# A change to a kernel

A Trainium2 kernel in Tile. Each change is traced through the code before it is run; then its result is given, and at the end why.

## The inputs

From the reference program:

~~~python
D_MODEL = 1024
BATCH = 1
SEQ = 512
DEPTH = 1
GRID_W = 64
CTX_LEN = 256
EPS = 1e-6
N_MOD = 6
SSD_EXPAND = 2
D_SSD = SSD_EXPAND * D_MODEL
SSD_HEADDIM = 64
SSD_HEADS = D_SSD // SSD_HEADDIM
SSD_GROUPS = 4
SSD_HPG = SSD_HEADS // SSD_GROUPS
SSD_STATE = 128
SSD_CONV = 3
SSD_CHUNK = 128
D_BC = SSD_GROUPS * SSD_STATE
D_XBC = D_SSD + 2 * D_BC
DT_MIN = 1e-3
DT_MAX = 1e-1
ATT_HEADS = 16
ATT_KV_HEADS = 4
ATT_GROUP = ATT_HEADS // ATT_KV_HEADS
ATT_HEADDIM = 64
WINDOW = 128
ATT_BLOCK = 128
D_Q = ATT_HEADS * ATT_HEADDIM
D_KV = ATT_KV_HEADS * ATT_HEADDIM
ROPE_BASE = 10000.0
D_FF = 2816
FFN_CONV = 3
N_BRANCH = 2
Z0 = 0
XBC0 = Z0 + D_SSD
DT0 = XBC0 + D_XBC
Q0 = DT0 + 2 * SSD_HEADS
K0 = Q0 + D_Q
V0 = K0 + D_KV
G0 = V0 + D_KV
D_IN = G0 + N_BRANCH * D_MODEL
DEPTH_2 = 4
N_MIXERS = 3
N_SGU_LAYERS = (DEPTH_2 + 2) // 3
N_RWKV_LAYERS = (DEPTH_2 + 1) // 3
N_MLA_LAYERS = DEPTH_2 // 3
RMS_EPS = 1e-6
SGU_WIDTH = 2 * D_MODEL
SGU_CHUNK = 128
SGU_GROUPS = 8
MLA_ROPE = 64
def setup_inputs(seed=0):
    out = dict(first_inputs(seed))
    for name, value in second_inputs(seed + 1).items():
        if name != "x":
            out[name + "_2"] = value
    return out
def setup_inputs(seed=0):
    import zlib
    import numpy as np
    out = dict(_drawn_inputs(seed))
    spreads = {}
    factors = {'ctx': 3.501,
     'b_mod': 4.769,
     'norm1_g': 3.985,
     'norm2_g': 3.273,
     'ssd_conv_b': 8.0,
     'ssd_d': 26.944,
     'ssd_norm_g': 6.044,
     'att_sink': 8.0,
     'ffn_conv_b': 8.0,
     'ctx_2': 4.617,
     'c_ctx_2': 2.815,
     'sgu_gain_2': 8.0,
     'sgu_b_s_2': 8.0,
     'rwkv_w_lora1_2': 4.47,
     'rwkv_w_lora2_2': 4.64,
     'rwkv_a0_2': 8.0,
     'rwkv_k_k_2': 8.0,
     'rwkv_k_a_2': 8.0,
     'rwkv_ln_gain_2': 8.0,
     'rwkv_ln_bias_2': 8.0,
     'mla_q_norm_2': 8.0,
     'mla_kv_norm_2': 8.0,
     'mla_w_uq_2': 3.778,
     'mla_qk_gain_q_2': 8.0,
     'mla_qk_gain_k_2': 8.0}
    for name, (base, spread) in spreads.items():
        noise = np.random.default_rng([zlib.crc32(name.encode()), seed]).standard_normal(out[name].shape)
        drawn = base * np.exp(spread * noise) if base else spread * noise
        out[name] = __import__('jax').numpy.asarray(drawn.astype(out[name].dtype))
    for name, factor in factors.items():
        out[name] = (out[name] * factor).astype(out[name].dtype)
    return out
~~~

## The kernel

This version passes the check below. Parts that the changes do not touch are left out, as marked.

~~~python
from contextlib import ExitStack
from itertools import chain
import numpy as np
import concourse.bass as bass
import concourse.tile as tile
from concourse import mybir
F32 = mybir.dt.float32
F32R = mybir.dt.float32r
BF16 = mybir.dt.bfloat16
AF = mybir.ActivationFunctionType
ALU = mybir.AluOpType
PSUM = bass.MemoryType.PSUM
DRAM = bass.MemoryType.DRAM
AX = mybir.AxisListType
P = 128
D = 1024
L = 512
LC = 256
# ... lines 19 to 25 left out
class Core:
    def __init__(self, ctx, tc, A):
        self.ctx, self.tc, self.nc, self.A = ctx, tc, tc.nc, A
        self.const = ctx.enter_context(tc.tile_pool(name="const", bufs=1))
        self.modp = ctx.enter_context(tc.tile_pool(name="modp", bufs=1))
        self.dram = ctx.enter_context(tc.tile_pool(name="dram", bufs=1, space=DRAM))
        self.sm = ctx.enter_context(tc.tile_pool(name="sm", bufs=2))
# ... lines 33 to 38 left out
        self.ident = self.const.tile([P, P], F32, name="ident")
        nc.sync.dma_start(self.ident, A["c_ident"])
# ... lines 41 to 49 left out
    def open_ps(self, ctx, g=4, m=4, w=0, side="left"):
        mk = lambda n, b: ctx.enter_context(self.tc.tile_pool(name=self.nm(n), bufs=b, space=PSUM, side=side))
        self.pg, self.pm = mk("pg", g), mk("pm", m)
        if w:
            self.pw = mk("pw", w)
    def nm(self, s):
        self.uid += 1
        return f"{s}_{self.uid}"
    def w(self, src, shape):
# ... lines 59 to 71 left out
        if i % 3 in self.pool_w:
            nc.gpsimd.tensor_tensor(lo, raw, hi.bitcast(F32), op=ALU.subtract)
        else:
            nc.vector.tensor_tensor(lo, raw, hi.bitcast(F32), op=ALU.subtract)
# ... lines 76 to 81 left out
    def split(self, hi, lo, src, k=0):
# ... lines 83 to 87 left out
        nc.vector.tensor_tensor(lo, src, hi.bitcast(F32), op=ALU.subtract)
    def mod(self, wsrc, bias, conds, outs, mul=1.0, add=0.0, gain=None):
# ... lines 90 to 101 left out
        for acc, out in zip(accs, outs):
            hi, lo = (self.mp.tile([P, D], F32R, tag="mraw", bufs=2, name=self.nm("mpart")) for _ in range(2))
            nc.scalar.activation(hi, acc, AF.Copy)
            nc.gpsimd.tensor_tensor(lo, acc, hi.bitcast(F32), op=ALU.subtract)
            row = self.dram.tile([1, D], F32, name=self.nm("mrow"))
            for half in range(2):
                sl = slice(half * L, half * L + L)
# ... lines 109 to 114 left out
            nc.vector.tensor_tensor(out, out, bias, op=ALU.add)
# ... lines 116 to 130 left out
    def mod_pe(self, pool, wsrc, bias, conds, outs, add=0.0, gain=None):
        nc = self.nc
        pv = [self.pg.tile([P, L], F32, tag="g", name=self.nm("pmv")) for _ in range(2)]
        for k2 in range(0, KD, 2):
# ... lines 135 to 139 left out
            for k in range(2):
                for w in (hi, lo):
                    for j in range(2):
                        nc.tensor.matmul(pv[j][0:4, :], conds[:, k2 + k, :], w[:, k, j * L:(j + 1) * L],
                                         start=k2 + k == 0 and w is hi, stop=k2 + k == KD - 1 and w is lo)
        row = pool.tile([P, D], F32, tag="mrow", bufs=2, name=self.nm("mrow"))
        pt = self.pg.tile([P, KD, 4], F32, tag="g", name=self.nm("pmt"))
        nc.vector.tensor_copy(row[0:4, 0:L], pv[0][0:4, :])
        nc.scalar.activation(row[0:4, L:D], pv[1][0:4, :], AF.Copy)
        for fb in range(KD):
            nc.tensor.transpose(pt[:, fb, :], row[0:4, fb * P:(fb + 1) * P], self.ident[0:4, 0:4])
        for c, out in enumerate(outs):
            nc.vector.scalar_tensor_tensor(out, pt[:, :, c], add, bias, op0=ALU.add, op1=ALU.add)
            nc.vector.tensor_tensor(out, pt[:, :, 2 + c], out, op=ALU.add)
            if gain is not None:
                nc.vector.tensor_tensor(out, out, gain, op=ALU.mult)
    def ss_add(self, acc, b, first, pool, scale=1.0, eng=None, tag="t1"):
        nc = self.nc
        if first:
            nc.scalar.activation(acc, b, AF.Square, scale=scale)
            return
        sq = pool.tile([P, b.shape[-1]], F32, tag=tag, bufs=2, name=self.nm("sq"))
        nc.scalar.activation(sq, b, AF.Square, scale=scale)
        (eng or nc.vector).tensor_tensor(acc, acc, sq, op=ALU.add)
# ... lines 164 to 169 left out
    def rms_rows(self, blocks, n, width, pool, eng=None):
        acc = pool.tile([P, n], F32, tag=f"t0{n}", bufs=1, name=self.nm("ssa"))
# ... lines 172 to 183 left out
    def rows(self, r, nt):
        nc = self.nc
        out = self.pm.tile([P, nt, P], F32, tag="m", name=self.nm("prs"))
        for j in range(nt):
            self.last_row = nc.tensor.transpose(out[:, j, :], r[:, j:j + 1].to_broadcast([P, P]), self.ident)
        return out.rearrange("p a b -> p (a b)")
    def norm_mod(self, blocks, n, s1, sh, pool, tag, keep=None, dst=None, rs=None):
        nc = self.nc
        if rs is None:
            rs = self.rms_rows(blocks, n, D, pool)
        out = []
        for fb in range(KD):
            t = pool.tile([P, n], F32, tag="t2", bufs=2, name=self.nm("nt"))
            nc.vector.scalar_tensor_tensor(t, blocks[fb], s1[:, fb:fb + 1], rs, op0=ALU.mult, op1=ALU.mult)
            if keep is not None:
                nc.scalar.activation(keep[fb], t, AF.Identity, bias=sh[:, fb:fb + 1])
# ... lines 200 to 205 left out
            nc.scalar.activation(hi, t, AF.Identity, bias=sh[:, fb:fb + 1])
            self.last_lo = nc.vector.scalar_tensor_tensor(lo, t, sh[:, fb:fb + 1], hi.bitcast(F32), op0=ALU.add, op1=ALU.subtract)
            out.append((hi, lo))
        return out
    def gemm(self, ps, w, X, f0, n0=0, n=None, fw=P, k0=0, first=True, last=True):
# ... lines 211 to 221 left out
def sgu_values(K, pool, X, nt, wv, fcs, vs, ssq, outer=(), nv=8):
    nc = K.nc
    for fc in fcs:
# ... lines 225 to 227 left out
        for ts in jobs:
            ps = {t: K.pg.tile([P, 256], F32, tag="g", name=K.nm("pv")) for t in ts}
# ... lines 230 to 234 left out
            for t in ts:
                nc.scalar.activation(vt[:, t, :], ps[t], AF.Gelu_apprx_tanh)
                junk = pool.tile([P, 256], F32, tag="junk", bufs=2, name=K.nm("junk"))
                nc.scalar.activation(junk, vt[:, t, :], AF.Square, accum_out=ssq[:, t, fc:fc + 1])
        vs.append(vt)
def sgu_rest(K, pool, x, n, X, vs, ssq, wuz, wout, gain, ws, bs, gate, done=None):
    nc = K.nc
    nt = n // P
    F = 2 * D
    ss = pool.tile([P, nt], F32, tag="ss", name=K.nm("ss"))
    nc.vector.reduce_sum(ss, ssq, axis=AX.X)
    rs = K.rs_small(ss, nt, F)
    for t in range(nt):
        for fc in range(8):
            nc.vector.tensor_scalar(vs[fc][:, t, :], vs[fc][:, t, :], rs[:, t:t + 1], None, op0=ALU.mult)
    S = []
# ... lines 251 to 289 left out
T = L + LC
CH = 64
NS = T // CH
class Rwkv:
    def __init__(self, K, ctx, W):
        self.K, self.W, self.c_h = K, W, ExitStack()
        nc, tc = K.nc, K.tc
        self.keep = keep = ctx.enter_context(tc.tile_pool(name="rk", bufs=1, side="right"))
        for n in ("mu", "w0", "a0", "k_k", "k_a", "ln_gain", "ln_bias", "r_k", "bones2", "rmask"):
# ... lines 299 to 308 left out
    def shift(self, pool, x, r, s1, sh, lat):
        K, nc = self.K, self.K.nc
        n, c0 = (L, LC + 2) if lat else (LC, 1)
        K.norm_mod(x, n, s1, sh, pool, "h", keep=[h[:, c0:c0 + n] for h in self.h], rs=K.rows(r, n // P))
        for i, (h, xx) in enumerate(zip(self.h, self.xx)):
            s = pool.tile([P, n], F32, tag="s" if lat else "t2", bufs=2, name=K.nm("sh"))
            (nc.vector if i % 2 else nc.gpsimd).tensor_tensor(s, h[:, c0 - 1:c0 - 1 + n], h[:, c0 + 1:c0 + 1 + n], op=ALU.add)
            nc.vector.scalar_tensor_tensor(xx[:, c0 - 1:c0 - 1 + n], s, 0.5, h[:, c0:c0 + n], op0=ALU.mult, op1=ALU.subtract)
    def run(self, ctx, ctx_shift, XD, xc_in, gates):
        K, W = self.K, self.W
# ... lines 319 to 321 left out
        FE = [[[dp.tile([P, NS, P], F32, name=f"fe{hp}_{d}{j}") for j in range(2)] for d in range(2)] for hp in range(8)]
        TD = [dp.tile([64, NS, 4, CH], F32, name=f"td{hp}") for hp in range(8)]
        RD = [dp.tile([P, T], F32, name=f"rd{hp}") for hp in range(8)]
        ZD = [dp.tile([P, T], F32, name=f"zd{hp}") for hp in range(8)]
        VT = [dp.tile([T, D], F32, name=f"vt{d}") for d in range(2)]
        XZ = [dp.tile([P, T + 1], F32, name=f"xz{k}") for k in range(KD)]
        gam = self.keep.tile([P, 16, NS], F32, name="gam")
        bon = self.keep.tile([P, 8, NS, 2], F32, name="bon")
        with ExitStack() as c1:
            xa = c1.enter_context(tc.tile_pool(name="rxa", bufs=1))
            K.open_w(c1, 2, 3)
            with ExitStack() as c2:
                K.open_ps(c2)
                X, lo1 = _rwkv_project(K, c2, xa, self.h, self.xx, ctx_shift, W, RD, XZ, VT)
# ... lines 336 to 338 left out
            K.pw = c_s.enter_context(tc.tile_pool(name="rpw", bufs=1, space=PSUM, side="right"))
            with ExitStack() as c2:
# ... lines 341 to 343 left out
                late = _rwkv_features(K, xa, pool, ri, X, W, lo1, RD, FE, TD, gam, bon, XZ, ZD)
        K.pool_w = (2,)
# ... lines 346 to 349 left out
        with ExitStack() as c2:
            pool0 = c2.enter_context(tc.tile_pool(name="rs0", bufs=1, side="right"))
            ps = c2.enter_context(tc.tile_pool(name="rsp", bufs=1, space=PSUM))
            rest = _rwkv_scan(K, (pool0, pool), ps, W, FE, TD, VT, ZD, O, gam, bon, late)
        c_i.close()
        K.open_w(ctx, 2, 2, side="right")
        keep = c_xc.enter_context(tc.tile_pool(name="xc", bufs=1, side="right"))
# ... lines 357 to 359 left out
        with ExitStack() as c3:
# ... lines 361 to 373 left out
            X = []
# ... lines 375 to 408 left out
CT, LT = slice(0, LC), slice(LC, T)
def _rwkv_proj(K, X, wsrc, l0=LC + 1, last=False):
# ... lines 411 to 414 left out
        K.gemm(pc, w, X, 0, 0, LC, k0=4 * a, first=a == 0, last=a == 1)
        mm = K.gemm(pl, w, X, 0, l0, L, k0=4 * a, first=a == 0, last=a == 1)
    return (pc, pl, mm) if last else (pc, pl)
def _rwkv_project(K, ctx, xa, h, xx, ctx_shift, W, RD, XZ, VT):
# ... lines 419 to 422 left out
    ALL, XC, XL = slice(0, T + 1), slice(0, LC), slice(LC + 1, T + 1)
    def mixed(i, fb, sl=ALL):
        a = pool.tile([P, TP - 2], F32, tag="xm", bufs=2, name=K.nm("xm"))[:, sl]
        hs = slice(sl.start + 1, sl.stop + 1)
# ... lines 427 to 434 left out
    def part(i, fb, X, sl):
# ... lines 436 to 438 left out
        (nc.vector if fb % 2 else nc.gpsimd).tensor_tensor(lo, a, hi.bitcast(F32), op=ALU.subtract)
    def lora(i, fn):
        X = [variant(4 + i, k, pool) for k in range(KD)]
# ... lines 442 to 446 left out
        for d in range(2):
            rows, oth = slice(d * 64, d * 64 + 64), slice(64 - d * 64, 128 - d * 64)
            s = lo1[i][d]
            nc.scalar.activation(s[rows], t[rows], AF.Copy)
            nc.vector.tensor_tensor(s[oth], t[rows], s[rows].bitcast(F32), op=ALU.subtract)
# ... lines 452 to 461 left out
    def r_parts(sl, c0):
        n = sl.stop - sl.start
        ps = [K.pg.tile([P, n], F32, tag="g", name=K.nm("pr")) for _ in range(NFIRST)]
        for a in range(2):
            ws = [K.w(W["w_in"][0, fb, a], [P, 4, P]) for fb in range(NFIRST)]
            for k in range(4):
                x = [t[:, c0:c0 + n] for t in XR[a * 4 + k]]
# ... lines 469 to 491 left out
    for fb in range(8):
# ... lines 493 to 495 left out
        for d in range(2):
# ... lines 497 to 502 left out
            for q in range(2):
                pt = K.pm.tile([P, 3, P], F32, tag="m", name=K.nm("pvt"))
                for t in range(3):
                    nc.tensor.transpose(pt[:, t, :], o[:, (q * 3 + t) * P:(q * 3 + t + 1) * P], K.ident)
                v = pool.tile([P, 3, P], F32, tag="vo", bufs=2, name=K.nm("vo"))
                if q:
                    nc.scalar.activation(v, pt, AF.Copy)
                else:
                    nc.vector.tensor_copy(v, pt)
                nc.sync.dma_start(VT[d][q * 384:(q + 1) * 384, fb * P:(fb + 1) * P].rearrange("(t p) f -> p t f", p=P), v)
    return XK, lo1
def _rwkv_features(K, xa, gpool, ipool, X, W, lo1, RD, FE, TD, gam, bon, XZ, ZD):
# ... lines 515 to 528 left out
    rmask = pool.tile([P, NS, CH], F32, name="rmask")
    nc.gpsimd.memset(rmask, 1.0)
    nc.gpsimd.memset(rmask[:, :, 0:1], 0.0)
    TL = [K.dram.tile([96, 32, 32], F32, name=K.nm("tl")) for _ in range(8)]
    TV = [K.dram.tile([48, 32, 32], F32, name=K.nm("tv")) for _ in range(8)]
    MD = K.dram.tile([8, 2, NS, 2, 2, 32, 32], F32, name=K.nm("md"))
    tt = ipool.tile([64, NS, 4, CH], F32, name="tt")
    nc.gpsimd.memset(tt[32:64, :, :, 0:32], 0.0)
    def keys(hp):
# ... lines 538 to 543 left out
        sq = gpool.tile([P, T], F32, tag="th", bufs=3, name=K.nm("sq"))
        nc.scalar.activation(sq, k, AF.Square, scale=nkk_v[:, hp:hp + 1])
        ps = K.pm.tile([P, 12], F32, tag="m", name=K.nm("pkk"))
        for t in range(6):
            nc.tensor.matmul(ps[:, 2 * t:2 * t + 2], sq[:, t * P:(t + 1) * P], W["bones2"], start=True, stop=True)
        rs = K.rs_small(ps, 12, 1.0, 1e-12)
        nc.gpsimd.tensor_copy(sq.rearrange("p (c o) -> p c o", o=64), rs.rearrange("p (c o) -> p c o", o=1).to_broadcast([P, 12, 64]))
        nkk = pool.tile([P, T], F32, tag="nkk", bufs=2, name=K.nm("nkk"))
        for sl in (slice(0, L), slice(L, T)):
            n = sl.stop - sl.start
            pk = K.pm.tile([P, n], F32, tag="m", name=K.nm("pkt"))
            for t in range(n // P):
                t0 = sl.start + t * P
                nc.tensor.transpose(pk[:, t * P:(t + 1) * P], sq[:, t0:t0 + P], K.ident)
            nc.vector.scalar_tensor_tensor(nkk[:, sl], k[:, sl], nkk_v[:, hp:hp + 1], pk, op0=ALU.mult, op1=ALU.mult)
        return k, r, nkk
    def direction(hp, d, k, r, nkk, l2):
        ds_ = slice(d * CH, (d + 1) * CH)
        def lora(i, bias, tag, bufs):
            src = lo1[i][d]
            o = gpool.tile([P, T], F32, tag=tag, bufs=bufs, name=K.nm("th"))
            for sl in (CT, LT):
# ... lines 566 to 570 left out
                nc.scalar.activation(dst if d == 0 else dst[:, ::-1], p, AF.Tanh, bias=bias, scale=0.5)
# ... lines 572 to 575 left out
        parts = (slice(0, T),) if d == 0 else (CT, LT)
        chunks = lambda t: t.rearrange("p (a b) -> p a b", b=CH)
        e2 = lora(0, w0h[:, d, hp:hp + 1], "th", 3)
        nc.scalar.activation(e2, e2, AF.Identity, bias=ncc, scale=-CC)
        nc.vector.tensor_tensor_scan(e2, rmask.rearrange("p a b -> p (a b)"), e2, 0.0, ALU.mult, ALU.add)
        e1 = pool.tile([P, NS, CH + 1], F32, tag="e1", bufs=2, name=K.nm("e1"))
        nc.gpsimd.memset(e1[:, :, 0:1], 1.0)
        e23 = chunks(e2)
        nc.scalar.activation(e1[:, :, 1:CH + 1], e23, AF.Exp)
        nc.scalar.activation(e2, e2, AF.Exp, scale=-1.0)
        nc.gpsimd.tensor_copy(gam[:, hp * 2 + d, :], e1[:, :, CH])
        a = lora(1, a0h[:, d, hp:hp + 1], "ak", 4)
        a3 = chunks(a)
        ra, bk = (pool.tile([P, NS, P], F32, tag=n, bufs=2, name=K.nm(n)) for n in ("ra", "bk"))
        for sl in parts:
            q = slice(sl.start // CH, sl.stop // CH)
            n3, r3 = chunks(nkk[:, sl]), chunks(r[:, sl])
            if d:
                n3, r3 = n3[:, ::-1, ::-1], r3[:, ::-1, :]
# ... lines 595 to 601 stand in the diff
                for h in range(2):
                    rows = slice(h * 64, h * 64 + 64)
                    mm = nc.tensor.matmul(pM[rows, c, :], bk[rows, q + c, 0:64], ra[rows, q + c, 64:128], start=True, stop=True)
            for c in range(2):
                last = nc.scalar.activation(mt[c][:, q:q + n, :], pM[:, :, 32 * c:32 * c + 32], AF.Copy)
        for h in range(2):
            for b_ in range(2):
                r0 = h * 64 + 32 * b_
                nc.sync.dma_start(MD[hp, b_, :, d, h].rearrange("c s t -> s c t"), mt[b_][r0:r0 + 32])
        nc.scalar.activation(a, a, AF.Identity, bias=ka1[:, hp:hp + 1], scale=ka2[:, hp:hp + 1])
        for sl in parts:
            q = slice(sl.start // CH, sl.stop // CH)
            r3 = chunks(r[:, sl])
            nc.gpsimd.tensor_tensor(a[:, sl], a[:, sl], rv(k, sl), op=ALU.mult)
            if d:
                nc.vector.tensor_tensor(ra[:, q, 0:64], r3[:, ::-1, :], e1[:, q, 1:CH + 1][:, :, ::-1], op=ALU.mult)
            else:
                nc.vector.tensor_tensor(ra[:, q, 0:64], r3, e1[:, q, 1:CH + 1], op=ALU.mult)
        nc.sync.dma_start(FE[hp][d][0], ra)
        nc.gpsimd.tensor_tensor(bk[:, :, 64:128], a3, e23, op=ALU.mult)
        nc.sync.dma_start(FE[hp][d][1], bk)
        return mt[1], a, (mm, last)
    def bonus(hp, r, aks):
        kds = aks[0]
        for sl in (CT, LT):
            nc.gpsimd.tensor_tensor(kds[:, sl], kds[:, sl], aks[1][:, sl][:, ::-1], op=ALU.add)
        nc.vector.scalar_tensor_tensor(kds, kds, W["r_k"][:, hp:hp + 1], r, op0=ALU.mult, op1=ALU.mult)
# ... lines 629 to 635 stand in the diff
            yield from _rwkv_inverse(K, ipool, mts[p], TL[p], TV[p], tt, TD[p])
    mts, done = {}, []
    nxt = keys(0)
    for hp in range(8):
        k, r, nkk = nxt
        l2 = K.w(W["lora2"][hp], [P, 4, P])
        if hp < 7:
            nxt = keys(hp + 1)
        d0 = direction(hp, 0, k, r, nkk, l2)
        with K.tc.issue_after(d0[2][0].ins), K.tc.issue_after(d0[2][1].ins):
            for _ in inverses(hp):
                pass
        d1 = direction(hp, 1, k, r, nkk, l2)
        mts[hp], aks, _ = zip(d0, d1)
# ... lines 650 to 656 stand in the diff
    for k in range(KD):
        a = gpool.tile([P, T], F32, tag="ak", bufs=4, name=K.nm("xz"))
        nc.sync.dma_start(a[:, CT], XZ[k][:, CT])
        nc.sync.dma_start(a[:, LT], XZ[k][:, LC + 1:T + 1])
        hi = xa.tile([P, T + 1], F32R, tag="xvh", bufs=8, name=K.nm("xzh"))
        lo = xa.tile([P, T + 1], F32R, tag="xvl", bufs=8, name=K.nm("xzl"))
        K.split(hi[:, 0:T], lo[:, 0:T], a)
        X.append((hi, lo))
    for hp in range(8):
        pc, pl = _rwkv_proj(K, X, W["w_in"][3, hp], LC)
        o = gpool.tile([P, T], F32, tag="th", bufs=3, name=K.nm("zo"))
        for sl, p in ((CT, pc), (LT, pl)):
# ... lines 669 to 673 left out
def _rwkv_diagonal(K, pool, MD, TL, TV, i):
    nc = K.nc
    lm = pool.tile([P, 32, 32], F32, tag="lm", bufs=2, name=K.nm("lm"))
    nc.sync.dma_start(lm, MD.rearrange("p b c d h s t -> (p b c d h) s t")[i * P:(i + 1) * P])
    lw = pool.tile([P, 32, 32], F32, tag="lw", bufs=2, name=K.nm("lw"))
    nc.gpsimd.memset(lw, 0.0)
    nc.gpsimd.memset(lw.rearrange("l s t -> l (s t)")[:, ::33], 1.0)
    for u in range(31, 0, -1):
        tm = pool.tile([P, 16, 17], F32, tag="tm", bufs=2, name=K.nm("tm"))
        tv = tm.rearrange("l a b -> l (a b)")[:, 0:u * (32 - u)].rearrange("l (a b) -> l a b", a=u)
        nc.vector.tensor_tensor(tv, lm[:, 0:u, u:u + 1].to_broadcast([P, u, 32 - u]),
                                lw[:, u:u + 1, u:32].to_broadcast([P, u, 32 - u]), op=ALU.mult)
        nc.vector.tensor_tensor(lw[:, 0:u, u:32], lw[:, 0:u, u:32], tv, op=ALU.add)
    lt = lm
    nc.scalar.activation(lt.rearrange("l t s -> l s t"), lw, AF.Copy)
    u0 = i * P
    while u0 < (i + 1) * P:
        hp, u = divmod(u0, 96)
        n = min(96 - u, (i + 1) * P - u0)
        l0 = u0 - i * P
        nc.sync.dma_start(TL[hp][u:u + n], lw[l0:l0 + n])
        if u < 48:
            m = min(48 - u, n)
            nc.scalar.dma_start(TV[hp][u:u + m], lt[l0:l0 + m])
        u0 += n
def _rwkv_inverse(K, pool, mts, tl, tv, tt, td):
# ... lines 700 to 703 left out
    v1 = pool.tile([P, NS, 2, 32], F32, tag="v1", bufs=1, name=K.nm("v1"))
# ... lines 705 to 707 left out
    for q in (0, 6):
        for h in range(2):
            rows = slice(h * 64, h * 64 + 32)
            pq = K.pw.tile([P, 6, 2, 32], F32, tag="w", name=K.nm("pq"))
# ... lines 712 to 717 left out
            pw = K.pw.tile([P, 6, 2, 32], F32, tag="w", name=K.nm("pw"))
            for c in range(6):
                for d in range(2):
                    nc.tensor.matmul(pw[0:32, c, d, :], qs[32:64, c, d, :], tt[32:64, q + c, d * 2 + h, 32:64], start=True, stop=True)
            nc.scalar.activation(tt[0:32, q:q + 6, h::2, 32:64], pw[0:32], AF.Copy)
            yield
    nc.sync.dma_start(td, tt)
def _rwkv_scan(K, pools, psum, W, FE, TD, VT, ZD, O, gam, bon, late):
# ... lines 726 to 729 left out
    def prepare(n, hp, seg, out):
        pool = pools[n % 2]
        st = slice(seg * 4, seg * 4 + 4)
# ... lines 733 to 746 left out
        for d in range(2):
            v = VT[d][seg * 256:seg * 256 + 256, hp * P:(hp + 1) * P].rearrange("(i p) f -> p i f", p=CH)
# ... lines 749 to 752 left out
        for d in range(2):
            ks = pools[1].tile([P, 4, P], F32, tag="ks", bufs=2, name=K.nm("ks"))
            pb = psum.tile([P, 4, P], F32, tag="pb", name=K.nm("pb"))
            gc = gam[:, hp * 2 + d, seg * 4:seg * 4 + 4].rearrange("p (c o) -> p c o", o=1)
            nc.gpsimd.tensor_tensor(ks, kb[:, :, d, :], gc.to_broadcast([P, 4, P]), op=ALU.mult)
            for i in range(4):
                nc.tensor.transpose(pb[:, i, :], ks[:, i, :], K.ident)
            nc.scalar.activation(bk[:, :, d, :], pb, AF.Copy)
# ... lines 761 to 771 left out
    def chunk(hp, seg, i, tiles, y):
# ... lines 773 to 776 left out
        pz, py = (c2[0:64, a:a + 4].rearrange("p (d h) v -> p d h v", d=2) for a in (0, 4))
# ... lines 778 to 789 left out
        for d in range(2):
            gc = gam[:, hp * 2 + d, seg * 4 + i:seg * 4 + i + 1]
            for h in range(2):
                rows = slice(h * 64, h * 64 + 64)
# ... lines 794 to 804 left out
    outs, tiles, ys, ahead = [], {}, {}, [iter(()), iter(())]
# ... lines 806 to 809 left out
    for step in range(4 * 12 + 2):
        for q in range(2):
# ... lines 812 to 815 left out
            if i == 0:
                cur = tiles[q] = tiles.pop((hp, seg))
                for h in range(2):
                    rows = slice(h * 64, h * 64 + 64)
# ... lines 820 to 836 left out
            for _ in ahead[q]:
                pass
            y = ys[q]
            if seg == 0:
                jobs = [(y, y, 0)]
            elif seg == 1:
                ysv[hp] = y
                continue
            else:
                jobs = [(ysv[hp], y, LC), (y, ysv[hp], LC + 256)]
            for y0, y1, t0 in jobs:
                outs.append(lambda a=(hp, y0, y1, t0): _rwkv_out(K, pool, W, *a, VT, ZD, O, bon))
    return outs
# ... lines 850 to 886 stand in the diff
    nc, tc = K.nc, K.tc
    (scl, scc), (shl, shc), (gate,) = mods
    dp = K.dram
    ZD = [dp.tile([P, L], F32, name=f"mz{h}") for h in range(16)]
    OD = [dp.tile([P, L], F32, name=f"mo{h}") for h in range(16)]
    with ExitStack() as cx:
        keep = cx.enter_context(tc.tile_pool(name="mk", bufs=1))
        kr = (keep.tile([P, T], F32R, name="krh"), keep.tile([P, T], F32R, name="krl"))
        ssr = keep.tile([P, 6], F32, name="ssr")
        c_in = ExitStack()
        def rope(pool, dst_f, src):
            sw = pool.tile([P, L], F32, tag="sw", bufs=1, name=K.nm("sw"))
# ... lines 899 to 904 left out
        with ExitStack() as c1:
# ... lines 906 to 908 left out
            XC = K.norm_mod(xc, LC, scc, shc, pool, "c", rs=K.rows(rows[0], 2))
# ... lines 910 to 917 left out
            tmp = c_in.enter_context(tc.tile_pool(name="mt", bufs=1, side="right"))
            zp = c_z.enter_context(tc.tile_pool(name="mx", bufs=1, side="right"))
            XL = [tuple(zp.tile([P, L], F32R, name=f"xl{i}{k}") for i in range(2)) for k in range(KD)]
            K.norm_mod(x, L, scl, shl, pool, "l", rs=K.rows(rows[1], 4), dst=XL)
            def normed(blocks, g, dst, n, n0, width):
                rs = K.rms_rows(blocks, n, width, pool)
                for i, b in enumerate(blocks):
                    t = pool.tile([P, n], F32, tag="t2", bufs=2, name=K.nm("cn"))
                    nc.vector.scalar_tensor_tensor(t, b, g[:, i:i + 1], rs, op0=ALU.mult, op1=ALU.mult)
# ... lines 927 to 938 left out
            for X, sl in ((XC, CT), (XL, LT)):
# ... lines 940 to 942 left out
                nc.scalar.activation(sqr[0:64, sl], p, AF.Square)
# ... lines 944 to 981 left out
        if True:
# ... lines 983 to 985 left out
            psum = c2.enter_context(tc.tile_pool(name="mhp", bufs=1, space=PSUM))
# ... lines 987 to 1020 left out
def mla_out(K, pool, src, wdram, a, x, gate):
    nc = K.nc
    X = []
# ... lines 1024 to 1035 left out
def _mla_heads(K, pool, vpool, tmp, W, cqn, kvn, ssr, rope, made):
    nc = K.nc
    SC = 192.0 ** -0.5
    for hp in range(8):
# ... lines 1040 to 1045 left out
        nc.scalar.activation(sqr, p, AF.Square)
# ... lines 1047 to 1050 left out
        for q, n in ((qp, "qp"), (qrf, "qr")):
            S = [pool.tile([P, L], F32R, tag=f"{n}{hh}", bufs=2, name=K.nm(n)) for hh in range(2)]
            for hh in range(2):
                rows, oth = slice(hh * 64, hh * 64 + 64), slice(64 - hh * 64, 128 - hh * 64)
                nc.scalar.activation(S[hh][rows], q[rows], AF.Copy)
                nc.vector.tensor_tensor(S[hh][oth], q[rows], S[hh][rows].bitcast(F32), op=ALU.subtract)
            QR.append(S)
        yield
        for hh in range(2):
            h = hp * 2 + hh
            rows = slice(hh * 64, hh * 64 + 64)
# ... lines 1062 to 1064 left out
            sq = tmp.tile([P, L], F32, tag="sq", bufs=1, name=K.nm("sq"))
            nc.scalar.activation(sq, p, AF.Square)
            nc.gpsimd.tensor_tensor(sq[rows], sq[rows], sqr[rows], op=ALU.add)
            qnx = (pool.tile([P, L], F32R, tag="qnh", bufs=2, name=K.nm("qnh")), pool.tile([P, L], F32R, tag="qnl", bufs=2, name=K.nm("qnl")))
            nc.scalar.activation(qnx[0], p, AF.Copy, scale=W["gqn"])
            nc.vector.scalar_tensor_tensor(qnx[1], p, W["gqn"], qnx[0].bitcast(F32), op0=ALU.mult, op1=ALU.subtract)
            yield
            pq = K.pm.tile([P, 4], F32, tag="m", name=K.nm("pssq"))
            for t in range(4):
                tt = slice(t * P, (t + 1) * P)
                nc.tensor.matmul(pq[:, t:t + 1], sq[:, tt], K.ones[:, 0:1], start=True, stop=True)
# ... lines 1076 to 1085 left out
            for sl in (CT, LT):
# ... lines 1087 to 1089 left out
                nc.scalar.activation(sk[:, sl], p, AF.Square)
                nc.scalar.activation(knx[0][:, sl], p, AF.Copy, scale=W["gkn"])
                nc.vector.scalar_tensor_tensor(knx[1][:, sl], p, W["gkn"], knx[0][:, sl].bitcast(F32), op0=ALU.mult, op1=ALU.subtract)
# ... lines 1093 to 1101 left out
            for t0, nt in ((0, 4), (4, 2)):
                prx = K.pm.tile([P, nt, P], F32, tag="m", name=K.nm("prx"))
                for t in range(nt):
                    nc.tensor.transpose(prx[:, t, :], rk[:, t0 + t:t0 + t + 1].to_broadcast([P, P]), K.ident)
                nc.scalar.activation(rkb[:, t0 * P:(t0 + nt) * P], prx.rearrange("p a b -> p (a b)"), AF.Copy)
            if hh == 0:
                yield
                vx = tuple(vpool[0].tile([P, 6, 256], F32R, tag=n, bufs=2, name=K.nm(n)) for n in ("vh", "vl"))
                for t in range(6):
                    p = K.pg.tile([P, 256], F32, tag="g", name=K.nm("pv"))
# ... lines 1112 to 1115 left out
                    nc.vector.tensor_tensor(vx[1][:, t, :], p, vx[0][:, t, :].bitcast(F32), op=ALU.subtract)
# ... lines 1117 to 1120 left out
def _mla_scores(K, pool, psum, h, operands, kr, Ps):
    nc = K.nc
    qnx, qp, qr, knx, vx, rqs, rqn, rkb = operands
    rows = slice((h % 2) * 64, (h % 2) * 64 + 64)
    for t in range(4):
        tt = slice(t * P, (t + 1) * P)
# ... lines 1127 to 1138 left out
        nc.scalar.activation(sc, sc, AF.Exp, bias=nb, scale=rqs[:, t:t + 1], accum_out=den)
# ... lines 1140 to 1144 left out
def _mla_values(K, pool, psum, h, operands, Ps, ZD, OD):
# ... lines 1146 to 1150 left out
    for kt in range(6):
        pt = psum.tile([P, 4, P], F32, tag="t", bufs=2, name=K.nm("pt"))
        for t in range(4):
            nc.tensor.transpose(pt[:, t, :], Ps[t][:, kt * P:(kt + 1) * P], K.ident)
        px = (pool.tile([P, L], F32R, tag="pth", bufs=2, name=K.nm("pth")), pool.tile([P, L], F32R, tag="ptl", bufs=2, name=K.nm("ptl")))
        ptf = pt.rearrange("p a b -> p (a b)")
        nc.scalar.activation(px[0], ptf, AF.Copy)
        nc.vector.tensor_tensor(px[1], ptf, px[0].bitcast(F32), op=ALU.subtract)
        vsl = slice((h % 2) * P, (h % 2) * P + P)
# ... lines 1160 to 1169 left out
def attention(K, XL, XC, W, GD, AD, steps):
    nc, tc = K.nc, K.tc
    with ExitStack() as cx:
        pool = cx.enter_context(tc.tile_pool(name="at", bufs=1))
        psum = cx.enter_context(tc.tile_pool(name="atp", bufs=1, space=PSUM))
# ... lines 1175 to 1199 left out
        def keys(i, src, sl):
            for hh in range(2):
                rows = slice(hh * 64, hh * 64 + 64)
                for half in range(2):
                    nc.scalar.activation(kh[2 * i + hh][half * 64:half * 64 + 64, sl], src[rows], AF.Copy)
                nc.vector.tensor_tensor(kl[i][rows, sl], src[rows], kh[2 * i + hh][rows, sl].bitcast(F32), op=ALU.subtract)
# ... lines 1206 to 1215 left out
        for t in range(6):
            X, t0 = (XC, t * P) if t < 2 else (XL, (t - 2) * P)
            p = K.pg.tile([P, 256], F32, tag="g", name=K.nm("pv"))
            for k in range(KD):
                xk = (X[k][0][:, t0:t0 + P], X[k][1][:, t0:t0 + P])
# ... lines 1221 to 1223 left out
            nc.vector.tensor_tensor(v[:, t, :, 64:128], p4, v[:, t, :, 0:64].bitcast(F32), op=ALU.subtract)
        def fill():
            def queries(blk):
# ... lines 1227 to 1231 left out
                for hh in range(2):
                    rows, oth = slice(hh * 64, hh * 64 + 64), slice(64 - hh * 64, 128 - hh * 64)
                    s = pool.tile([P, L], F32R, tag=f"q{hh}", bufs=3, name=K.nm("qs"))
                    nc.scalar.activation(s[rows], q[rows], AF.Copy)
                    nc.vector.tensor_tensor(s[oth], q[rows], s[rows].bitcast(F32), op=ALU.subtract)
# ... lines 1237 to 1253 left out
        def scores(blk, hh, Ps, nbs, rds):
            kp, rows = blk // 4, slice(hh * 64, hh * 64 + 64)
# ... lines 1256 to 1258 left out
            for t in range(4):
# ... lines 1260 to 1262 left out
                tt = slice(t * P, (t + 1) * P)
                ws = slice(LC + lo * P, LC + hi * P)
                pw = ps[:, 1, 0:nw]
                nc.tensor.matmul(ps[:, 0, 256:512], q[:, tt], kh[kv][:, CT], start=True, stop=False)
                nc.tensor.matmul(ps[:, 0, 256:512], q[rows, tt], kl[kp][rows, CT], start=False, stop=True)
                nc.tensor.matmul(pw, q[:, tt], kh[kv][:, ws], start=True, stop=False)
                nc.tensor.matmul(pw, q[rows, tt], kl[kp][rows, ws], start=False, stop=False)
# ... lines 1270 to 1275 left out
                nc.vector.reduce_max(mx, s, axis=AX.X)
# ... lines 1277 to 1279 left out
                nc.scalar.activation(pr[:, 0:LC + nw], s, AF.Exp, bias=nb, scale=0.125, accum_out=rds[:, t:t + 1])
                Ps.append(pr)
                yield
        def values(blk, hh, Ps, nbs, rds):
# ... lines 1284 to 1286 left out
            def product(kt, c0, n, ph, pl):
                jobs = [(po[:, c0:c0 + n], v[:, kt, kv, :], ph), (po[0:64, c0:c0 + n], v[:, kt, kv, 0:64], pl)]
# ... lines 1289 to 1291 left out
            nc.scalar.activation(es, nbs, AF.Exp, bias=sink[:, head:head + 1])
# ... lines 1293 to 1295 left out
            for kt in (0, 2, 3, 4, 5, 1):
                ts = range(4) if kt < 2 else range(max(kt - 3, 0), min(kt, 4))
                n = len(ts) * P
                pt = K.pm.tile([P, 4, P], F32, tag="m", name=K.nm("pt"))
                for j, t in enumerate(ts):
                    c = kt if kt < 2 else kt - max(t - 1, 0)
                    nc.tensor.transpose(pt[:, j, :], Ps[t][:, c * P:(c + 1) * P], K.ident)
                ptf = pt.rearrange("p a b -> p (a b)")[:, 0:n]
# ... lines 1304 to 1306 left out
                nc.vector.tensor_tensor(pl, ptf, ph.bitcast(F32), op=ALU.subtract)
# ... lines 1308 to 1313 left out
            for t in range(4):
                nc.tensor.transpose(prd[0:64, t, :], rds[:, t:t + 1].to_broadcast([P, 64]), K.ident)
# ... lines 1316 to 1358 left out
def ssd_steps(K, XL, XC, W, keep, tmp, S):
# ... lines 1360 to 1378 left out
    S.update(cw=cw, cb=cb, ng=ng, db=db, mk=mk, dtT=dtT, dd=dd, laT=laT, ex=ex, wd=wd)
# ... lines 1380 to 1387 left out
    for X, sl in ((XC, CT), (XL, LT)):
# ... lines 1389 to 1392 left out
    pt = K.pm.tile([P, 6, 64], F32, tag="m", name=K.nm("pdtT"))
    for t in range(6):
        nc.tensor.transpose(pt[:, t, :], raw[:, t * P:(t + 1) * P], K.ident[0:64, 0:64])
    x = laT
    nc.vector.tensor_tensor(x, pt, dbias.to_broadcast([P, 6, 64]), op=ALU.add)
# ... lines 1398 to 1434 left out
    nc.vector.tensor_tensor(dd, dtT[:, :, 0:32], dtT[:, :, 32:64], op=ALU.subtract)
def ssd(K, XL, XC, W, V, YD, ssy):
    nc, tc = K.nc, K.tc
    with ExitStack() as cx:
        pool = cx.enter_context(tc.tile_pool(name="ss", bufs=1))
        psum = cx.enter_context(tc.tile_pool(name="ssp", bufs=1, space=PSUM))
        nc.vector.memset(ssy, 0.0)
        cur = {}
        for _ in _ssd_project(K, pool, XL, XC, W, V, 0, cur):
            pass
        for g in range(4):
            nxt, zs = {}, []
            fill = _chain(_ssd_gate(K, pool, XL, W, g, zs), _ssd_project(K, pool, XL, XC, W, V, g + 1, nxt) if g < 3 else ())
            y = pool.tile([P, 4, L], F32, tag="y", bufs=1, name=K.nm("y"))
            for _ in _ssd_scan(K, pool, psum, V, g, cur, y):
# ... lines 1450 to 1452 left out
            _ssd_finish(K, pool, psum, V, g, y, zs, YD, ssy)
# ... lines 1454 to 1457 left out
def _ssd_project(K, pool, XL, XC, W, V, g, out):
    nc = K.nc
    cw, cb = V["cw"], V["cb"]
    def conv(ps, n, fb):
        u = pool.tile([P, L], F32, tag="cu", bufs=2, name=K.nm("cu"))[:, :n]
        nc.scalar.activation(u, ps, AF.Identity, scale=cw[:, 1, fb:fb + 1], bias=cb[:, fb:fb + 1])
# ... lines 1464 to 1475 left out
    for j in range(6):
        fb = (g * 4 + j) if j < 4 else (16 + g if j == 4 else 20 + g)
        w = K.w(W["w_xbc"][fb], [P, KD, P])
        for X, n, nt in ((XC, LC, 2), (XL, L, 4)):
# ... lines 1480 to 1489 left out
            pt = K.pm.tile([P, nt, P], F32, tag="m", name=K.nm("pxT"))
            for i in range(nt):
                nc.tensor.transpose(pt[:, i, :], s[:, i * P:(i + 1) * P], K.ident)
# ... lines 1493 to 1496 left out
            nc.scalar.activation(dst, pt, AF.Copy)
# ... lines 1498 to 1509 left out
def _ssd_scan(K, pool, psum, V, g, A, y):
    nc = K.nc
    dtT, dd, laT, ex, wd, mk = (V[n] for n in ("dtT", "dd", "laT", "ex", "wd", "mk"))
    xT, BT, BF, CF = A["xT"], A["BT"], A["BF"], A["CF"]
    G = slice(g * 8, g * 8 + 8)
    def bc(ap, n=CH):
        return ap.rearrange("p (a o) -> p a o", o=1).to_broadcast([P, ap.shape[1], n])
    def hv(ap):
        return ap.rearrange("p (h v) -> p h v", v=CH)
    def states(t, d, S):
        o = d * 32 + g * 8
        x2 = pool.tile([P, 8, CH], F32, tag="x2", bufs=2, name=K.nm("x2"))
        nc.gpsimd.tensor_tensor(x2, hv(xT(t)), bc(wd[:, t, o:o + 8]), op=ALU.mult)
        p = psum.tile([P, 8, CH], F32, tag="s", name=K.nm("pst"))
        nc.tensor.matmul(p, BT(t), x2, start=True, stop=True)
        S2 = pool.tile([P, 8, CH], F32, tag=f"S{d}", bufs=2, name=K.nm("S"))
        if S is None:
            nc.scalar.activation(S2, p, AF.Copy)
        else:
            nc.gpsimd.tensor_tensor(S2, S, bc(ex[:, t, 128 + o:136 + o]), op=ALU.mult)
            nc.vector.tensor_tensor(S2, S2, p, op=ALU.add)
        return S2
    def off(t, d, S):
# ... lines 1533 to 1536 left out
        nc.vector.tensor_tensor(yo, p, bc(ex[:, t, o:o + 8]), op=ALU.mult)
# ... lines 1538 to 1541 left out
    for c in range(4):
# ... lines 1543 to 1549 left out
        nc.vector.tensor_tensor_reduce(junk, cbs, K.ident, 1.0, 0.0, ALU.mult, ALU.add, accum_out=cbd)
        skip = K.sm.tile([P, 8], F32, tag="skip", name=K.nm("skip"))
        nc.vector.scalar_tensor_tensor(skip, dtT[:, t, G], cbd, V["db"][:, G], op0=ALU.mult, op1=ALU.add)
        pd = psum.tile([P, 8, CH], F32, tag="d", name=K.nm("pyd"))
        for hb in range(2):
# ... lines 1555 to 1566 left out
            for i in range(4):
                nc.scalar.activation(dm[:, i, :], mk[:, 3], AF.Identity, scale=dd[:, t, h0 + i:h0 + i + 1], bias=dtT[:, t, 32 + h0 + i:33 + h0 + i])
# ... lines 1569 to 1578 left out
        nc.gpsimd.tensor_tensor(xd, hv(xT(t)), bc(skip), op=ALU.mult)
# ... lines 1580 to 1583 left out
    for c in range(3, -1, -1):
        t = c + 2
        yo = off(t, 1, Sb)
        yv = hv(y[:, c, :])
        nc.gpsimd.tensor_tensor(yv, yv, yo, op=ALU.add)
# ... lines 1589 to 1591 left out
def _ssd_finish(K, pool, psum, V, g, y, zs, YD, ssy):
    nc = K.nc
    pss = psum.tile([P, 4], F32, tag="q", name=K.nm("pss"))
    for j in range(4):
        z = zs[j]
        pt = K.pm.tile([P, 4, P], F32, tag="m", name=K.nm("pyT"))
        for c in range(4):
            nc.tensor.transpose(pt[:, c, :], y[:, c, j * P:(j + 1) * P], K.ident)
        nc.vector.tensor_tensor(z, pt.rearrange("p a b -> p (a b)"), z, op=ALU.mult)
        sq = pool.tile([P, L], F32, tag="sq", bufs=1, name=K.nm("sq"))
        nc.scalar.activation(sq, z, AF.Square)
        for c in range(4):
            nc.tensor.matmul(pss[:, c:c + 1], sq[:, c * P:(c + 1) * P], K.ones[:, 0:1],
# ... lines 1605 to 1608 left out
def mixer_out(K, x, W, YD, AD, GD, ssy, gate):
    nc, tc = K.nc, K.tc
    with ExitStack() as cx:
        pool = cx.enter_context(tc.tile_pool(name="mx", bufs=1))
        rs = K.sm.tile([P, 4], F32, tag="mrs", name="mrs")
        nc.vector.tensor_scalar(rs, ssy, 0.25, None, op0=ALU.mult)
# ... lines 1615 to 1617 left out
        def load(srcs, tag):
            X = []
# ... lines 1620 to 1651 left out
        K.pump_from = K.n_w + 14
# ... lines 1653 to 1658 left out
def ffn(K, x, r, s1, sh, gate, g, W, side):
    nc, tc = K.nc, K.tc
    with ExitStack() as cx:
# ... lines 1662 to 1668 left out
        X = K.norm_mod(x, L, s1, sh, pool, "f", rs=K.rows(r, 4))
# ... lines 1670 to 1718 left out
    row = np.repeat(np.arange(rows, dtype=np.float32), 64)
# ... lines 1720 to 1799 left out
def network(ctx, tc, A, out):
    nc = tc.nc
    K = Core(ctx, tc, A)
# ... lines 1803 to 1815 left out
    V = {}
    def add(j, key, conds, **kw):
        V[key] = [vp.tile([P, KD], F32, name=f"v_{key}_{n}") for n in range(len(conds))]
        K.modq.append((key, K.mod(A["mw"][j], MB[:, j], conds, V[key], **kw)))
    mod_stack = ExitStack()
    for key in ("sh1", "sc1"):
        V[key] = [vp.tile([P, KD], F32, name=f"v_{key}_{n}") for n in range(2)]
# ... lines 1823 to 1827 left out
        both = [cl2, cc2]
# ... lines 1829 to 1843 left out
    with ExitStack() as c1:
        K.open_w(c1, 2, 3)
        xx = c1.enter_context(tc.tile_pool(name="bx", bufs=1))
        XC = [tuple(xx.tile([P, LC], F32R, name=f"xc{h}{k}") for h in "hl") for k in range(8)]
        XL = [tuple(xx.tile([P, L], F32R, name=f"xl{h}{k}") for h in "hl") for k in range(8)]
# ... lines 1849 to 1865 left out
        K.mp = mod_stack.enter_context(tc.tile_pool(name="mp", bufs=1, side="right"))
# ... lines 1867 to 1869 left out
            return ssd_steps(K, XL, XC, sub("S"), sk, tmp, VS)
# ... lines 1871 to 1882 left out
    K.pump_every = 1
# ... lines 1884 to 1888 left out
    XC = [tuple(cp.tile([P, LC], F32R, name=f"cx{h}{k}") for h in "hl") for k in range(KD)]
    def ctx_norm(pool):
# ... lines 1891 to 1895 left out
        rs = K.rms_rows(xs, LC, D, pool, nc.gpsimd)
# ... lines 1897 to 1900 left out
        K.pool_w = (0, 2)
# ... lines 1902 to 1904 left out
    K.pool_w = (2,)
# ... lines 1906 to 1913 left out
    W = sub("G0")
# ... lines 1915 to 1919 left out
    with ExitStack() as c1:
# ... lines 1921 to 1924 left out
        rs = K.rows(f, 4)
        with tc.issue_after(K.last_row.ins):
            sgu_values(K, cp, XC, 2, W["wv"], range(1, NEARLY), vc, ssc, nv=NEARLY)
        X = K.norm_mod(x, L, sg, V["sh_0"][0], pool, "X", rs=rs)
# ... lines 1929 to 1941 left out
    R = Rwkv(K, ctx, sub("R"))
# ... lines 1943 to 1962 left out
        W = sub("L")
# ... lines 1964 to 1968 left out
        row = mla(K, x, xc, rows, c_xc, [V[f"{n}_2"] for n in ("sc", "sh", "gt")], W)
    W = sub("G1")
    with ExitStack() as c1:
# ... lines 1972 to 1974 left out
        X = K.norm_mod(x, L, V["sc_3"][0], V["sh_3"][0], pool, "X", rs=K.rows(row, 4))
# ... lines 1976 to 1993 left out
~~~

## The check

Each version is built for the chip and then run in the instruction-level simulator with its race detector on. The run must end, and the outputs must be finite and agree with the reference within bounds. A version can fail by a data race, a semaphore race, a deadlock, NaN or inf, wrong values, a read of memory that it has not written, or a refusal by the build. The simulator fills memory that was never written with NaN and refuses most reads of bytes that still belong to an earlier tile. Tile gives a tile its slot at its first write; tiles of one tag take their slots in the order in which the code first writes them, while other ready work may be reordered; a deadlock over slots is found when the kernel is built. The race detector takes semaphore waits and drains, with what follows from them, as order. Queue order serves between TensorE's matmuls and transposes, except in the row-tile case below; on another engine it does not order a compute instruction's write after an earlier compute instruction's read, whatever the distance. It also counts as data races, when nothing orders them, two engines on one PSUM bank and 32-partition quadrant, reads included; two matmuls from different row tiles of one tiling mode into one bank and quadrant; and two Pool instructions in which different Q7 cores both read or both write the same 16 partitions, the cores being counted from each operand's start partition. A wait on an engine's compute instruction covers its earlier compute instructions. Most reads of SBUF or PSUM bytes last written under another tensor's name are refused, padding included.

## Change 1, to the kernel above

~~~diff
--- before.py
+++ after.py
@@ -595,7 +595,7 @@
             nc.vector.scalar_tensor_tensor(bk[:, q, 0:64], a3[:, q], 1.0, n3, op0=ALU.add, op1=ALU.mult)
             nc.vector.tensor_tensor(ra[:, q, 64:128], n3, e1[:, q, 0:CH], op=ALU.mult)
         nc.vector.scalar_tensor_tensor(bk[:, :, 0:64], bk[:, :, 0:64], -0.5, e23, op0=ALU.mult, op1=ALU.mult)
-        mt = [(ipool if c else pool).tile([P, NS, 32], F32, tag=f"mt{c}", bufs=6 if c else 2, name=K.nm("mt")) for c in range(2)]
+        mt = [(ipool if c else pool).tile([P, NS, 32], F32, tag=f"mt{c}", bufs=8 if c else 2, name=K.nm("mt")) for c in range(2)]
         for q, n in ((0, 8), (8, 4)):
             pM = K.pm.tile([P, n, CH], F32, tag="m", name=K.nm("pM"))
             for c in range(n):
@@ -629,7 +629,7 @@
         pb = K.pm.tile([P, NS, 2], F32, tag="m", name=K.nm("pbo"))
         for c in range(NS):
             nc.tensor.matmul(pb[0:64, c, :], kds[:, c * CH:(c + 1) * CH], W["bones2"], start=True, stop=True)
-        nc.vector.tensor_copy(bon[0:64, hp], pb[0:64])
+        nc.vector.tensor_copy(bon[64:128, hp], pb[0:64])
     def inverses(hp):
         while done and done[0][0] <= hp:
             p = done.pop(0)[1]
@@ -650,7 +650,7 @@
         bonus(hp, r, aks)
         g = hp % 4
         if g:
-            _rwkv_diagonal(K, pool, MD, TL, TV, hp // 4 * 3 + g - 1)
+            _rwkv_diagonal(K, gpool, MD, TL, TV, hp // 4 * 3 + g - 1)
             done.extend((hp + LAG, p) for p in ((hp - 1,) if g < 3 else (hp - 1, hp)))
     c_f.close()
     X = []
@@ -850,37 +850,36 @@
 def _rwkv_out(K, pool, W, hp, y0, y1, t0, VT, ZD, O, bon):
     nc = K.nc
     R = slice(0, 64)
-    vo = pool.tile([P, 8, CH], F32, tag="vo", bufs=2, name=K.nm("vo"))
-    nc.sync.dma_start(vo[R].rearrange("p (i h) v -> p i (h v)", h=2), VT[0][t0:t0 + 256, hp * P:(hp + 1) * P].rearrange("(i p) f -> p i f", p=CH))
+    yv = pool.tile([P, 8, CH], F32, tag="y", bufs=2, name=K.nm("y"))
+    y3, vo, V = yv[R], yv[64:128], slice(64, 128)
+    nc.sync.dma_start(vo.rearrange("p (i h) v -> p i (h v)", h=2), VT[0][t0:t0 + 256, hp * P:(hp + 1) * P].rearrange("(i p) f -> p i f", p=CH))
     z = pool.tile([P, 256], F32, tag="oz", bufs=2, name=K.nm("oz"))
     nc.sync.dma_start(z, ZD[hp][:, t0:t0 + 256])
     def bc(ap):
         return ap.rearrange("p (a o) -> p a o", o=1).to_broadcast([64, 8, CH])
-    y = pool.tile([P, 4, 2, CH], F32, tag="y", bufs=2, name=K.nm("y"))
-    nc.vector.tensor_tensor(y[R], y0[R, :, 0], y1[R, ::-1, 1], op=ALU.add)
+    y = y3.rearrange("p (i h) v -> p i h v", h=2)
+    nc.vector.tensor_tensor(y, y0[R, :, 0], y1[R, ::-1, 1], op=ALU.add)
     mn = K.sm.tile([P, 8], F32, tag="mn", name=K.nm("mn"))
-    y3 = y.rearrange("p i h v -> p (i h) v")
-    nc.vector.reduce_sum(mn[R], y3[R], axis=AX.X)
+    nc.vector.reduce_sum(mn[R], y3, axis=AX.X)
     nc.vector.tensor_scalar(mn[R], mn[R], 1.0 / CH, None, op0=ALU.mult)
-    nc.gpsimd.tensor_tensor(y3[R], y3[R], bc(mn[R]), op=ALU.subtract)
+    nc.gpsimd.tensor_tensor(y3, y3, bc(mn[R]), op=ALU.subtract)
     sq = pool.tile([P, 8, CH], F32, tag="ysq", bufs=1, name=K.nm("ysq"))
-    nc.scalar.activation(sq[R], y3[R], AF.Square)
+    nc.scalar.activation(sq[R], y3, AF.Square)
     va = K.sm.tile([P, 8], F32, tag="va", name=K.nm("va"))
     nc.vector.reduce_sum(va[R], sq[R], axis=AX.X)
     nc.vector.tensor_scalar(va[R], va[R], 1.0 / CH, 64e-5, op0=ALU.mult, op1=ALU.add)
     rs = K.sm.tile([P, 8], F32, tag="vr", name=K.nm("vr"))
     nc.gpsimd.tensor_tensor(rs[R], va[R], K.mhalf[R, :8], op=ALU.pow)
-    nc.gpsimd.tensor_tensor(y3[R], y3[R], bc(rs[R]), op=ALU.mult)
+    nc.gpsimd.tensor_tensor(y3, y3, bc(rs[R]), op=ALU.mult)
     c0 = t0 // CH
-    nc.vector.tensor_tensor(vo[R], vo[R], bc(bon[R, hp, c0:c0 + 4].rearrange("p c h -> p (c h)")), op=ALU.mult)
-    pt = K.pw.tile([P, 2, 4, CH], F32, tag="w", name=K.nm("pt"))
+    nc.vector.tensor_tensor(vo, vo, bc(bon[V, hp, c0:c0 + 4].rearrange("p c h -> p (c h)")), op=ALU.mult)
+    pt = K.pw.tile([P, 4, 2, CH], F32, tag="w", name=K.nm("pt"))
     for i in range(4):
-        nc.tensor.transpose(pt[:, 0, i, :], y[R, i].rearrange("p h v -> p (h v)"), K.ident[R, 0:64])
-        nc.tensor.transpose(pt[:, 1, i, :], vo[R, 2 * i:2 * i + 2].rearrange("p h v -> p (h v)"), K.ident[R, 0:64])
-    pv = pt.rearrange("p a i v -> p a (i v)")
+        nc.tensor.transpose(pt[:, i].rearrange("p a t -> p (a t)"), yv[:, 2 * i:2 * i + 2].rearrange("p h v -> p (h v)"), K.ident)
     b = pool.tile([P, 256], F32, tag="ob", bufs=2, name=K.nm("ob"))
-    nc.scalar.activation(b, pv[:, 1], AF.Identity, bias=W["ln_bias"][:, hp:hp + 1])
-    nc.vector.scalar_tensor_tensor(b, pv[:, 0], W["ln_gain"][:, hp:hp + 1], b, op0=ALU.mult, op1=ALU.add)
+    b3 = b.rearrange("p (i t) -> p i t", t=CH)
+    nc.scalar.activation(b3, pt[:, :, 1], AF.Identity, bias=W["ln_bias"][:, hp:hp + 1])
+    nc.vector.scalar_tensor_tensor(b3, pt[:, :, 0], W["ln_gain"][:, hp:hp + 1], b3, op0=ALU.mult, op1=ALU.add)
     nc.gpsimd.tensor_tensor(O[hp][:, t0:t0 + 256], b, z, op=ALU.mult)
 NGATES = 12
 def mla(K, x, xc, rows, c_xc, mods, W):
~~~

### Trace

1. The hunks in order.
- Hunk 1: tag `mt1` in `ipool` goes from `bufs=6` to `bufs=8`. The tile is [128, 12, 32] fp32. Tag `mt0` stays at 2.
- Hunk 2: `bonus` copies `pb[0:64]` (PSUM, tag `m`) into `bon[64:128, hp]` instead of `bon[0:64, hp]`.
- Hunk 3: `_rwkv_diagonal` takes `gpool` instead of `pool`, so tags `lm`, `lw` and `tm` (bufs 2 each) move pool.
- Hunk 4: in `_rwkv_out`, tag `vo` goes. One tile `yv` [128, 8, 64] under tag `y` holds y on partitions 0-63 and v on 64-127. `bon` is read at `V`. `pt` in `K.pw` becomes [128, 4, 2, 64]. Eight 64-row transposes become four 128-row ones. `b` is written through the view `b3`.

2. Hunk 1. One slot is 12 × 32 × 4 = 1536 bytes per partition, so two more slots add 3072 bytes to `ipool`. Can more slots deadlock? `direction` writes one `mt1` tile per call, two per `hp`, released after `_rwkv_inverse` reads `mts[p]`. The order of first writes is unchanged, and each tile now waits for a release eight tiles back instead of six. That only loosens the slot waits. Space is taken up in step 4.

3. Hunk 2. `pb[0:64, c, :]` is written by twelve matmuls with `start=True, stop=True`, each on two columns of one bank. `nc.vector.tensor_copy(bon[64:128, hp], pb[0:64])` has one input, from PSUM partitions 0-63, and writes SBUF partitions 64-127, shapes [64, 12, 2] on both sides.
Is the shift of partitions legal? The Trainium skill, "VectorE: DVE Perf Modes", states that the compiler back end compares the start partitions of the SBUF inputs of the two-input instructions. Its model of held instructions treats the output's start quadrant as separate from the inputs'. A one-input copy has nothing to compare, both starts are quadrant starts (0 and 64), and the elements are 4-byte. The printed `nc.vector.tensor_tensor(s[oth], t[rows], ...)` lines also write a 64-partition half from the other half on this engine.
`bon` is [P, 8, NS, 2], so partitions 64-127 lie inside it. Partitions 0-63 are now never written. `_rwkv_scan` receives `bon` and its printed use is the hand-over to `_rwkv_out`; parts of its body are left out.

4. Hunk 3. Sizes per partition: `lm` 32 × 32 × 4 = 4096 bytes × 2, `lw` 4096 × 2, `tm` 16 × 17 × 4 = 1088 × 2. Together 8192 + 8192 + 2176 = 18560 bytes leave `pool` and enter `gpool`.
While `c_f` is open the total grows only by the 3072 bytes of step 2. After `c_f.close()`, `gpool` is still used (tags `ak`, `th`), so if `pool` belongs to `c_f`, the 18560 bytes now live longer, alongside `xvh` and `xvl` in `xa`. The lines that open `pool`, `gpool` and `ipool` are left out, so no total can be formed.
Do the tags collide in `gpool`? Its printed tags are `th` and `ak`; `lm`, `lw` and `tm` differ from both.
Calls by hand: hp 1, 2, 3 give i = 0, 1, 2; hp 5, 6, 7 give i = 3, 4, 5. Each call writes `lm` whole by DMA and `lw` whole by memset before reading. For `tm`, u = 31 uses 31 elements, u = 16 uses 256, u = 1 uses 31, all within 272, each written then read. Call i + 2 reuses the `lm` and `lw` slots of call i, whose last readers are its own DMAs into `TL` and `TV`, which wait on nothing later. No cycle arises.

5. Hunk 4, writes into `yv`. The DMA destination `vo.rearrange("p (i h) v -> p i (h v)", h=2)` is [64, 4, 128] on partitions 64-127; the source is [64, 4, 128] as before. It covers all 512 elements per partition. `tensor_tensor(y, y0[R, :, 0], y1[R, ::-1, 1])` writes [64, 4, 2, 64] on partitions 0-63, also 512 elements, with both inputs starting at 0. The whole tile is therefore written under the name `y` before the transposes read 128 partitions.
The first write is the DMA, which takes the slot. With `bufs=2`, call n waits for the four transposes of call n - 2, which depend on nothing in call n. Tag `y` stays at 2048 bytes a slot, and losing `vo` frees 4096 bytes.

6. Hunk 4, the normalisation. `reduce_sum(mn[R], y3)`, the subtract, the Square and the multiply by `bc(rs[R])` use the same bytes as the old `y3[R]`. The Pool instructions keep all operands at partition 0, so the Q7 cores are counted as before. They touch only partitions 0-63, disjoint from the DMA's half.

7. Hunk 4, the bonus multiply. `tensor_tensor(vo, vo, bc(bon[V, hp, c0:c0 + 4]...))` has two SBUF inputs. Do they start together? `vo` is `yv[64:128]` and `V` is `slice(64, 128)`, so both start at 64, and neither the refusal nor the two-quadrant hang applies. `t0` takes 0, 256 and 512, so `c0` is 0, 4 and 8 and the last slice is 8:12 of NS = 12. These are the bytes hunk 2 writes. Row 64 + p of `bon` holds what row p held, matching row 64 + p of `yv`.

8. Hunk 4, the transposes. The input `yv[:, 2i:2i+2]` flattens to [128, 128]: partitions (a, t), columns (h, v). With `y` indexed (i h), columns 2i and 2i + 1 are `y[R, i]`. The output has partitions (h v) and columns (a t), written to `pt[:, i]`: columns 0-127 for i = 0, 128-255 for i = 1, 384-511 for i = 3. The tile is 4 × 2 × 64 × 4 = 2048 bytes, one bank.
Does a later transpose damage an earlier one? The Trainium skill, "PSUM — Partial Sum Buffer", states that `first_mm` clears bits and not data, and that four transposes packed in one bank are fine since nothing accumulates. All four use the full 128 rows with `K.ident`, so no second row tile writes the bank. Thus `pt[:, i, 0]` is normalised y and `pt[:, i, 1]` is v times bonus.

9. Hunk 4, the evacuation. The activation reads `pt[:, :, 1]` [128, 4, 64] and writes all of `b3`, column i × 64 + t, the order of the old `pv[:, 1]`. The `scalar_tensor_tensor` reads `pt[:, :, 0]` as its one PSUM tensor input. Its SBUF operands, the `ln_gain` pointer and `b3`, start at 0, and every pattern has at most two free dimensions.
Do ScalarE and VectorE meet on the bank? The VectorE instruction reads `b3`, which the activation writes, so it waits for the activation's completion. The result is y × gain + (v × bonus + bias), as before. The printed diff replaces the old `pv[:, 0]` line, so no stale name remains.

10. Weighing. No printed line gives a fault: the layouts agree, every read byte is written under its tile's name, and the slot waits form no cycle. The open matter is SBUF space from the longer life of 18560 bytes in `gpool` and 3072 more in `ipool`, against 4096 freed later; it rests on unprinted lines. The riskiest new access is the 128-partition transpose read of `yv`, closed by the DMA into `vo` together with `tensor_tensor(y, y0[R, :, 0], y1[R, ::-1, 1], op=ALU.add)`. The forecast is a pass, with a refusal for space as the main remaining risk.

Verdict before the run: it passes the check (chance of passing: 66 in 100).

### Result

The version passed the check.

## Why change 1 passed

A near version failed with a data race:

~~~text
PsumBankConflict: PSUM bank conflict (core 0): PE WRITE(pt_4794_24884) and the earlier PE WRITE(pt_4794_24884) both use PSUM bank 7, partitions 0-31, and nothing orders them: the earlier instruction is PE instruction #13232 and engine PE is only synchronized with PE instructions through #13220. PSUM collision: two Tensor Engine matmuls from different row tiles (stationary operands at SBUF partitions 0 and 64, tiling mode 64x128) write the same PSUM bank quadrant (partitions 0-127 and 0-127) without ordering. The PE array runs different row tiles of one tiling mode concurrently; on trn2 this is NRT error 1004 (PSUM_COLLISION) at 4 or more fp32 columns per matmul and silently wrong sums at 1-2 [cut]
~~~

From that version to this one:

~~~diff
--- before.py
+++ after.py
@@ -874,12 +874,11 @@
     c0 = t0 // CH
     nc.vector.tensor_tensor(vo, vo, bc(bon[V, hp, c0:c0 + 4].rearrange("p c h -> p (c h)")), op=ALU.mult)
-    pt = K.pw.tile([P, 2, 4, CH], F32, tag="w", name=K.nm("pt"))
+    pt = K.pw.tile([P, 4, 2, CH], F32, tag="w", name=K.nm("pt"))
     for i in range(4):
-        nc.tensor.transpose(pt[:, 0, i, :], y3[:, 2 * i:2 * i + 2].rearrange("p h v -> p (h v)"), K.ident[R, R])
-        nc.tensor.transpose(pt[:, 1, i, :], vo[:, 2 * i:2 * i + 2].rearrange("p h v -> p (h v)"), K.ident[V, V])
-    pv = pt.rearrange("p a i v -> p a (i v)")
+        nc.tensor.transpose(pt[:, i].rearrange("p a t -> p (a t)"), yv[:, 2 * i:2 * i + 2].rearrange("p h v -> p (h v)"), K.ident)
     b = pool.tile([P, 256], F32, tag="ob", bufs=2, name=K.nm("ob"))
-    nc.scalar.activation(b, pv[:, 1], AF.Identity, bias=W["ln_bias"][:, hp:hp + 1])
-    nc.vector.scalar_tensor_tensor(b, pv[:, 0], W["ln_gain"][:, hp:hp + 1], b, op0=ALU.mult, op1=ALU.add)
+    b3 = b.rearrange("p (i t) -> p i t", t=CH)
+    nc.scalar.activation(b3, pt[:, :, 1], AF.Identity, bias=W["ln_bias"][:, hp:hp + 1])
+    nc.vector.scalar_tensor_tensor(b3, pt[:, :, 0], W["ln_gain"][:, hp:hp + 1], b3, op0=ALU.mult, op1=ALU.add)
     nc.gpsimd.tensor_tensor(O[hp][:, t0:t0 + 256], b, z, op=ALU.mult)
 NGATES = 12
~~~

The riskiest place is the one-bank PSUM tile `pt` in `_rwkv_out`, now that y sits on partitions 0-63 of `yv` and v on 64-127. In the near version, each trip issued two 64-row transposes into `pt`: one of `y3` with `K.ident[R, R]`, one of `vo` with `K.ident[V, V]`. The message reports PE writes from row tiles at SBUF partitions 0 and 64, tiling mode 64x128, into bank 7. It names the tile but not the lines; the pair is likely one `y3` and one `vo` transpose.

The rule stands in the message and in the Trainium skill, "PSUM — Partial Sum Buffer": different row tiles of one tiling mode may not write one bank and quadrant at the same time, and software must order them. The two sources agree. Disjoint columns do not help.

The original kernel also put eight transposes into this bank, but both operands started at partition 0 with `K.ident[R, 0:64]`. That was one row tile, so queue order sufficed.

This version is kept right by `nc.tensor.transpose(pt[:, i].rearrange("p a t -> p (a t)"), yv[:, 2 * i:2 * i + 2].rearrange("p h v -> p (h v)"), K.ident)`. Each of the four transposes takes all 128 rows, so no second row tile exists. They fill 4 × 128 fp32 columns, 2048 bytes. A run on the chip: not run.

The trace in hindsight. Step 8 decided it: "All four use the full 128 rows with `K.ident`, so no second row tile writes the bank" is the line that the near version lacked. Step 10 ranked the read of `yv` as riskiest, while the near version failed on the writes into `pt`. Step 4 rested on the left-out pool lines; the pass settles that the 18560 moved bytes and the 3072 added bytes fit. Step 3's "never written" for `bon` partitions 0-63, and step 2's release after `_rwkv_inverse`, rested on left-out lines; the pass shows no refused read and no slot deadlock. The partition-shifting copy into `bon[64:128, hp]` built and simulated; on the chip it was not run.

To carry over. When a change moves a transpose or matmul operand to another start partition, such as 64, list every TensorE write into the same PSUM tile and compare their row tiles. Two row tiles of one tiling mode into one bank and quadrant are not ordered by the queue, even on disjoint columns.
